# A change to a kernel

A Trainium2 kernel in Tile for eight cores. Each change is traced through the code before it is run; then its result is given, and at the end why.

## The inputs

From the reference program:

~~~python
D_MODEL = 1024
BATCH = 1
SEQ = 1024
DEPTH = 1
HEAD_DIM = 64
BLOCK = 128
NEG_INF = -1e30
A_HEADS = 8
A_KV_HEADS = 2
A_WINDOW = 128
B_HEADS = 8
B_PATTERNS = ((128, 1), (512, 4), (2048, 16))
C_HEADS = 8
IDX_HEADS = 4
IDX_DIM = 64
TOPK_MAX = 256
D_HEADS = 8
N_BRANCH = 4
BRANCH_WIDTH = 8 * HEAD_DIM
N_ALIBI_HEADS = A_HEADS + B_HEADS + C_HEADS
D_FF = 2816
CONV_WIDTH = 3
LN_EPS = 1e-5
DEEPNORM_ALPHA = (2 * DEPTH) ** 0.25
DEEPNORM_BETA = (8 * DEPTH) ** -0.25
IN_SPLIT_SIZES = (
    A_HEADS * HEAD_DIM, A_KV_HEADS * HEAD_DIM, A_KV_HEADS * HEAD_DIM,
    B_HEADS * HEAD_DIM, B_HEADS * HEAD_DIM, B_HEADS * HEAD_DIM,
    C_HEADS * HEAD_DIM, HEAD_DIM, HEAD_DIM, IDX_HEADS * IDX_DIM, IDX_DIM, IDX_HEADS,
    D_HEADS * HEAD_DIM, D_HEADS * HEAD_DIM, D_HEADS * HEAD_DIM, D_HEADS,
)
IN_WIDTH = sum(IN_SPLIT_SIZES)
kernel_name = "hybrid_gated_parallel_mixer_deepnorm"
_drawn_inputs = setup_float32
def setup_float32(seed: int = 0) -> dict:
    key = jax.random.key(0)
    ks = jax.random.split(key, 17)
    nrm = lambda k, shape, scale: jax.random.normal(k, shape, jnp.float32) * scale
    return {
        "x": nrm(ks[0], (BATCH, SEQ, D_MODEL), 1.0),
        "w_in": nrm(ks[1], (DEPTH, D_MODEL, IN_WIDTH), D_MODEL ** -0.5),
        "b_forget": jnp.linspace(1.0, 6.0, D_HEADS, dtype=jnp.float32)[None] + nrm(ks[2], (DEPTH, D_HEADS), 0.1),
        "sinks": nrm(ks[3], (DEPTH, A_HEADS), 0.5),
        "w_branch": nrm(ks[4], (DEPTH, N_BRANCH, BRANCH_WIDTH, D_MODEL), BRANCH_WIDTH ** -0.5),
        "w_gate": nrm(ks[5], (DEPTH, D_MODEL, N_BRANCH * D_MODEL), D_MODEL ** -0.5),
        "b_gate": nrm(ks[6], (DEPTH, N_BRANCH * D_MODEL), 0.1),
        "w_out": nrm(ks[7], (DEPTH, D_MODEL, D_MODEL), DEEPNORM_BETA * D_MODEL ** -0.5),
        "ln1_g": 1.0 + nrm(ks[8], (DEPTH, D_MODEL), 0.02),
        "ln1_b": nrm(ks[9], (DEPTH, D_MODEL), 0.02),
        "w_up": nrm(ks[10], (DEPTH, D_MODEL, D_FF), D_MODEL ** -0.5),
        "w_ffn_gate": nrm(ks[11], (DEPTH, D_MODEL, D_FF), D_MODEL ** -0.5),
        "conv_w": nrm(ks[12], (DEPTH, CONV_WIDTH, D_FF), CONV_WIDTH ** -0.5),
        "conv_b": nrm(ks[13], (DEPTH, D_FF), 0.02),
        "w_down": nrm(ks[14], (DEPTH, D_FF, D_MODEL), DEEPNORM_BETA * D_FF ** -0.5),
        "ln2_g": 1.0 + nrm(ks[15], (DEPTH, D_MODEL), 0.02),
        "ln2_b": nrm(ks[16], (DEPTH, D_MODEL), 0.02),
    }
def setup_float32(seed=0):
    import zlib
    import numpy as np
    out = dict(_drawn_inputs(seed))
    spreads = {}
    factors = {'sinks': 6.62,
     'b_gate': 7.101,
     'ln1_g': 2.854,
     'ln1_b': 2.708,
     'conv_b': 8.0,
     'ln2_g': 2.863,
     'ln2_b': 2.858}
    for name, (base, spread) in spreads.items():
        noise = np.random.default_rng([zlib.crc32(name.encode()), seed]).standard_normal(out[name].shape)
        drawn = base * np.exp(spread * noise) if base else spread * noise
        out[name] = jnp.asarray(drawn.astype(out[name].dtype))
    for name, factor in factors.items():
        out[name] = (out[name] * factor).astype(out[name].dtype)
    return out
def setup_inputs():
    return {k: jnp.asarray(v).astype(jnp.bfloat16) for k, v in setup_float32(0).items()}
~~~

## The kernel

This version passes the check below.

~~~python
from contextlib import ExitStack
import numpy as np
import ml_dtypes
import concourse.bass as bass
from concourse import mybir
from concourse.kernels.custom_comms import mesh
BF = mybir.dt.bfloat16
F32 = mybir.dt.float32
ACT = mybir.ActivationFunctionType
ALU = mybir.AluOpType
AX = mybir.AxisListType
G8 = [list(range(8))]
NEG = -1.0e30
ALPHA = 2.0 ** 0.25
LN_EPS = 1e-5
TOPK = 256
OFF = dict(aq=0, ak=512, av=640, bq=768, bk=1280, bv=1792, cq=2304, ck=2816, cv=2880,
           ciq=2944, cik=3200, ciw=3264, dq=3268, dk=3780, dv=4292, df=4804)
NBIS = 18
def input_shard_spec():
    return {}
def _split3(a):
    a = np.asarray(a, np.float32)
    h = a.astype(ml_dtypes.bfloat16)
    r = a - h.astype(np.float32)
    m = r.astype(ml_dtypes.bfloat16)
    r = r - m.astype(np.float32)
    return h, m, r.astype(ml_dtypes.bfloat16)
def _consts():
    bf = ml_dtypes.bfloat16
    p = np.arange(128)[:, None]
    j = np.arange(128)[None, :]
    ident = np.eye(128, dtype=np.float32).astype(bf)
    causal = np.where(j <= p, 0.0, NEG).astype(bf)
    prev = np.where(j > p, 0.0, NEG).astype(bf)
    jj = np.arange(1024)[None, :]
    d = 896 + p - jj
    cnt = ((d >= 0) & (d <= 128)).astype(np.float32)
    cnt += ((d >= 0) & (d <= 512) & (d % 4 == 0))
    cnt += ((d >= 0) & (d <= 2048) & (d % 16 == 0))
    with np.errstate(divide="ignore"):
        mb = np.where(cnt > 0, np.log(np.maximum(cnt, 1.0)), NEG).astype(bf)
    masks = np.concatenate([prev, causal, mb], axis=1)
    s = np.exp2(-8.0 * np.arange(1, 25, dtype=np.float32) / 24).astype(np.float32)
    sa, sb, sc = s[0::3], s[1::3], s[2::3]
    n = np.arange(1024)
    khi = (n // 128 * 128).astype(np.float32)
    klo = (n % 128).astype(np.float32)
    one = np.ones(1024, np.float32)
    augk = np.stack([khi] * 3 + [klo] * 3 + [one] * 3).astype(bf)
    def augq(slope, rows):
        sl = [np.full(len(rows), float(v), np.float32) for v in _split3(slope)]
        qs = [v.astype(np.float32) for v in _split3(-(np.float32(slope) * rows.astype(np.float32)))]
        return np.stack(sl + sl + qs).astype(bf)
    qab = np.stack([np.stack([augq(sa[c], n), augq(sb[c], n)], axis=1) for c in range(8)])
    qc = np.stack([np.stack([augq(sc[h], n[c * 128:(c + 1) * 128]) for h in range(8)], axis=1) for c in range(8)])
    pw = np.repeat(np.exp2(-np.arange(NBIS + 1, dtype=np.float32))[None], 128, axis=0)
    tri = (np.arange(128)[:, None] <= np.arange(128)[None, :]).astype(np.float32)
    st8 = np.zeros((128, 8), np.float32)
    st8[:8] = (np.arange(8)[:, None] < np.arange(8)[None, :])
    qpos = (np.arange(8)[:, None] * 128 + np.arange(128)[None, :]).astype(np.float32)[..., None]
    return dict(ident=ident, masks=masks, augk=augk, qab=qab, qc=qc,
                tri=np.concatenate([tri, st8, pw], axis=1), qpos=qpos)
def kernel(tc, ins, outs):
    nc = tc.nc
    sy, act, dve, pe, pool = nc.sync, nc.scalar, nc.vector, nc.tensor, nc.gpsimd
    C = {k: nc.inline_tensor(np.ascontiguousarray(v), name="cst_" + k) for k, v in _consts().items()}
    spid = sy.partition_id()
    vpid = dve.partition_id()
    x = ins["x"][0]
    w_in = ins["w_in"][0]
    out = outs[0][0]
    KB = 1024
    with tc.sbuf_pool(name="cp", bufs=1) as cp, tc.sbuf_pool(name="wp", bufs=1) as wp, \
         tc.psum_pool(name="ps", bufs=1) as ps, \
         tc.tile_pool(name="dp", bufs=1, space=bass.MemoryType.DRAM) as dp, ExitStack() as est:
        ap_cm = tc.sbuf_pool(name="ap", bufs=1)
        ap = ap_cm.__enter__()
        def S_tile(name):
            return ps.tile([128, 1024], F32, tag="S", bufs=2, name=name)
        def T_tile(name, dt=BF):
            return ps.tile([128, 1024 if dt == BF else 512], dt, tag="T", bufs=2, name=name)
        def M_tile(name):
            return ps.tile([128, 512], F32, tag="M", bufs=1, name=name)
        def O_tile(name):
            o_cnt[0] += 1
            return o_bank[:, o_cnt[0] % 2]
        o_bank = ps.tile([128, 2, 4, 64], F32, tag="O", bufs=1, name="o_bank")
        o_cnt = [0]
        R1, R2, R3 = 0, 45 * KB, 89 * KB
        R4, R6 = R2 + 24 * KB, 137 * KB
        ident_t = cp.tile([128, 128], BF, name="ident")
        ident = ident_t[:]
        sy.dma_start(out=ident, in_=C["ident"][:])
        xo = cp.tile([128, 1024], BF, name="xo")
        sy.dma_start(out=xo[:], in_=x[bass.ds(spid * 128, 128), :])
        wK = wp.tile([128, 8, 452], BF, name="wK", offset=R1)
        def load_wk(o, n):
            sy.dma_start(out=wK[:, :, o:o + n], in_=w_in[:, 2816 + o:2816 + o + n].rearrange("(k p) c -> p k c", p=128))
        load_wk(0, 128)
        load_wk(384, 68)
        qpos = cp.tile([128, 1], F32, name="qpos")
        sy.dma_start(out=qpos[:], in_=C["qpos"][bass.ds(spid, 1)].rearrange("o p i -> (o p) i"))
        tri = cp.tile([128, 136 + NBIS + 1], F32, name="tri")
        sy.dma_start(out=tri[:], in_=C["tri"][:])
        xr = [wp.tile([128, 1024], BF, name="xr%d" % b, offset=R3 + 2048 * b) for b in range(8)]
        wH = wp.tile([128, 8, 584], BF, name="wH", offset=R1 + 7232 + 8192)
        def load_head(j, nm):
            o = OFF[nm] + ((spid // 4) * 64 if nm in ("ak", "av") else spid * 64)
            sy.dma_start(out=wH[:, :, j * 64:(j + 1) * 64], in_=w_in[:, bass.ds(o, 64)].rearrange("(k p) c -> p k c", p=128))
        HCOL = ["bq", "bk", "dq", "dk", "aq", "ak", "av", "bv", "dv"]
        for b in range(8):
            for h in range(2):
                sy.dma_start(out=xr[b][:, 512 * h:512 * h + 512], in_=x[b * 128:(b + 1) * 128, 512 * h:512 * h + 512])
            if b in (5, 6):
                load_head(b - 5, HCOL[b - 5])
        for nm in ("bv", "dv", "av"):
            load_head(HCOL.index(nm), nm)
        sy.dma_start(out=wH[:, :, 576:577], in_=w_in[:, bass.ds(OFF["df"] + spid, 1)].rearrange("(k p) c -> p k c", p=128))
        for o in (128, 256):
            load_wk(o, 128)
        qkT = {nm: ap.tile([73, 1024], BF, name="T" + nm) for nm in ("bq", "bk", "dq", "dk", "aq", "ak")}
        qcT = wp.tile([73, 8, 128], BF, name="qcT", offset=R4)
        ckT = wp.tile([73, 1024], BF, name="ckT", offset=R4 + 2048)
        ciqT = ap.tile([128, 4, 128], BF, name="ciqT")
        masks = cp.tile([128, 256 + 1024], BF, name="masks")
        maskA, causal, maskB = masks[:, 0:256], masks[:, 128:256], masks[:, 256:1280]
        sy.dma_start(out=masks[:], in_=C["masks"][:])
        sk0 = cp.tile([128, 2], BF, name="sk0")
        sy.dma_start(out=sk0[:, 0:1], in_=ins["sinks"][0:1, bass.ds(spid, 1)].to_broadcast([128, 1]))
        sy.dma_start(out=sk0[:, 1:2], in_=ins["b_forget"][0:1, bass.ds(spid, 1)].to_broadcast([128, 1]))
        for i, nm in ((1, "b"), (0, "a")):
            sy.dma_start(out=qkT[nm + "k"][64:73, :], in_=C["augk"][:])
            sy.dma_start(out=qkT[nm + "q"][64:73, :], in_=C["qab"][bass.ds(spid, 1), :, i, :].rearrange("o a q -> (o a) q"))
        for nm in ("dq", "dk", "aq", "ak"):
            load_head(HCOL.index(nm), nm)
        wQ = wp.tile([128, 8, 512], BF, name="wQ", offset=R1 + 7232)
        for h in range(2):
            sy.dma_start(out=wQ[:, 4 * h:4 * h + 4, :],
                         in_=w_in[512 * h:512 * h + 512, 2304:2816].rearrange("(k p) c -> p k c", p=128))
        sy.dma_start(out=qcT[64:73, :, :], in_=C["qc"][bass.ds(spid, 1)].rearrange("o a h q -> (o a) h q"))
        sy.dma_start(out=ckT[64:73, :], in_=C["augk"][:])
        vr = cp.tile([128, 128], BF, name="vr")
        vr2 = cp.tile([8, 128], BF, name="vr2")
        dve.memset(vr[0:32, :], 0.0)
        sy.dma_start(out=vr[0:4, :], in_=ins["b_gate"][0, bass.ds(spid * 512, 512)].rearrange("(t p) -> t p", p=128))
        sy.dma_start(out=vr[32:98, :], in_=ins["conv_w"][0].rearrange("j (t p) -> (j t) p", p=128))
        sy.dma_start(out=vr[98:120, :], in_=ins["conv_b"][0].rearrange("(t p) -> t p", p=128))
        sy.dma_start(out=vr[120:128, :], in_=ins["ln1_g"][0].rearrange("(t p) -> t p", p=128))
        sy.dma_start(out=vr2[:], in_=ins["ln1_b"][0].rearrange("(t p) -> t p", p=128))
        dve.memset(qkT["dq"][64:73, :], 1.0)
        sk = cp.tile([128, 3], F32, name="sk")
        dve.tensor_copy(out=sk[:, 0:2], in_=sk0[:])
        dve.tensor_scalar(out=sk[:, 2:3], in0=sk[:, 0:1], scalar1=-1.0, scalar2=None, op0=ALU.mult)
        zer = cp.tile([128, 1], BF, name="zer")
        dve.memset(zer[:], 0.0)
        gt = ap.tile([128, 32, 128], BF, name="gt")
        vecs = cp.tile([128, 136], F32, name="vecs")
        bg2 = cp.tile([128, 4], F32, name="bg2")
        cw, cb = vecs[:, 32:98], vecs[:, 98:120]
        g1, b1 = vecs[:, 120:128], vecs[:, 128:136]
        wg = wp.tile([128, 8, 512], BF, name="wg", offset=R2 + 8 * KB)
        gs = wp.tile([128, 8, 4, 128], BF, name="gs", offset=R2 + 16 * KB)
        for h in range(4):
            sy.dma_start(out=wg[:, 2 * h:2 * h + 2, :],
                         in_=ins["w_gate"][0, 256 * h:256 * h + 256, bass.ds(spid * 512, 512)].rearrange("(k p) c -> p k c", p=128))
        def gate(u):
            j, half = u // 2, u % 2
            m = M_tile("gm")
            for k in range(8):
                pe.matmul(m[:].rearrange("p (r q) -> p r q", r=4), lhsT=wg[:, k, j * 128:j * 128 + 128], rhs=xT[:, 4 * half:4 * half + 4, k, :],
                          start=(k == 0), stop=(k == 7))
            act.activation(gs[:, 4 * half:4 * half + 4, j, :], m[:].rearrange("p (r q) -> p r q", r=4), ACT.Tanh,
                           scale=0.5, bias=bg2[:, j:j + 1])
        xoT = ap.tile([128, 8, 128], BF, name="xoT")
        t0 = T_tile("t0")
        for k in range(8):
            pe.transpose(t0[:, k * 128:(k + 1) * 128], xo[:, k * 128:(k + 1) * 128], ident)
        dve.tensor_copy(out=xoT[:].rearrange("p k r -> p (k r)"), in_=t0[:])
        mine = ap.tile([128, 192], BF, name="mine")
        rec = wp.tile([128, 8, 192], BF, name="rec", offset=R4 + 4096)
        kc = M_tile("kc")
        for half, o in ((0, 0), (1, 384)):
            for k in range(8):
                pe.matmul(kc[64 * half:64 * half + 64, 0:128], lhsT=wK[:, k, o:o + 64], rhs=xoT[:, k, :],
                          start=(k == 0), stop=(k == 7))
        for k in range(8):
            pe.matmul(kc[:, 128:192], lhsT=xoT[:, k, :], rhs=wK[:, k, 64:128], start=(k == 0), stop=(k == 7))
        dve.tensor_copy(out=mine[:], in_=kc[:, 0:192])
        mesh.tile_mesh_allgather_device(tc, rec[:], mine[:], "R p f -> S p R f", replica_groups=G8, stream="kv")
        xT = wp.tile([128, 8, 8, 128], BF, name="xT", offset=R1 + 7232 + 8192 + 9344)
        def x_transpose(b):
            t = T_tile("tx")
            for k in range(8):
                pe.transpose(t[:, k * 128:(k + 1) * 128], xr[b][:, k * 128:(k + 1) * 128], ident)
            o = xT[:, b, :, :].rearrange("p k q -> p (k q)")
            if b % 2 == 0:
                dve.tensor_copy(out=o, in_=t[:])
            else:
                act.copy(o, t[:])
        for b in range(8):
            x_transpose(b)
        def proj_qk(j, qn, kn):
            for half in range(2):
                s = S_tile("pj")
                for k in range(8):
                    pe.matmul(s[:, 0:512].rearrange("p (r q) -> p r q", r=4), lhsT=wH[:, k, j * 128:j * 128 + 128],
                              rhs=xT[:, 4 * half:4 * half + 4, k, :], start=(k == 0), stop=(k == 7))
                c = slice(half * 512, half * 512 + 512)
                if half == 0:
                    act.activation(qkT[qn][0:64, c], s[0:64, 0:512], ACT.Copy, scale=0.125)
                    act.copy(qkT[kn][0:64, c], s[64:128, 0:512])
                else:
                    dve.tensor_scalar(out=qkT[qn][0:64, c], in0=s[0:64, 0:512], scalar1=0.125, scalar2=None, op0=ALU.mult)
                    dve.tensor_copy(out=qkT[kn][0:64, c], in_=s[64:128, 0:512])
        proj_qk(0, "bq", "bk")
        vsb = wp.tile([128, 8, 192], BF, name="vsb", offset=R4 + 7168)
        fl = cp.tile([128, 8], F32, name="fl")
        for b0 in range(0, 8, 4):
            m = S_tile("pv")
            for b in range(b0, b0 + 4):
                o = (b - b0) * 256
                for k in range(8):
                    pe.matmul(m[:, o:o + 193], lhsT=xT[:, b, k, :], rhs=wH[:, k, 384:577],
                              start=(k == 0), stop=(k == 7))
            mm = m[:].rearrange("p (b f) -> p b f", b=4)
            act.copy(vsb[:, b0:b0 + 4, :], mm[:, :, 0:192])
            dve.tensor_copy(out=fl[:, b0:b0 + 4].unsqueeze(2), in_=mm[:, :, 192:193])
        iw = cp.tile([128, 4], F32, name="iw")
        qp = M_tile("qi")
        for h in range(4):
            for k in range(8):
                pe.matmul(qp[64:128, h * 128:(h + 1) * 128],
                          lhsT=wK[:, k, 128 + h * 64:192 + h * 64], rhs=xoT[:, k, :], start=(k == 0), stop=(k == 7))
        qw = T_tile("qw", F32)
        for k in range(8):
            pe.matmul(qw[:, 0:4], lhsT=xoT[:, k, :], rhs=wK[:, k, 448:452], start=(k == 0), stop=(k == 7))
        act.activation(ciqT[64:128, :, :].rearrange("p h q -> p (h q)"), qp[64:128, :], ACT.Copy)
        dve.tensor_copy(out=iw[:], in_=qw[:, 0:4])
        score = wp.tile([128, 1024], F32, name="score", offset=R6)
        kio = wp.tile([128, 1024], F32, name="kio", offset=R6 + 4096)
        rels = [wp.tile([128, 1024], F32, name="rel%d" % i, offset=R6 + 8192 + 4096 * i) for i in range(2)]
        cum = wp.tile([128, 1024], F32, name="cum", offset=R6 + 4096)
        junk = wp.tile([128, 1024], BF, name="junk", offset=R6 + 12288)
        junk2 = wp.tile([128, 1024], BF, name="junk2", offset=R6 + 12288 + 2048)
        th = cp.tile([128, 8], F32, name="th")
        H = cp.tile([128, NBIS + 1], F32, name="H")
        lo0, hi0, mid, c1, s2, g, rem, lo = (th[:, i:i + 1] for i in range(8))
        pool.iota(kio[:], pattern=[[1, 1024]], base=0, channel_multiplier=0, allow_small_or_imprecise_dtypes=True)
        dve.tensor_scalar(out=kio[:], in0=kio[:], scalar1=qpos[:, 0:1], scalar2=NEG, op0=ALU.is_gt, op1=ALU.mult)
        for h in range(4):
            rel = rels[h % 2]
            for hf in range(2):
                m = T_tile("si", F32)
                pe.matmul(m[:].rearrange("p (r q) -> p r q", r=4), lhsT=ciqT[64:128, h, :],
                          rhs=rec[64:128, 4 * hf:4 * hf + 4, 0:128], start=True, stop=True)
                act.activation(rel[:, 512 * hf:512 * hf + 512], m[:], ACT.Relu, scale=0.125)
            if h == 0:
                dve.tensor_scalar(out=score[:], in0=rel[:], scalar1=iw[:, 0:1], scalar2=None, op0=ALU.mult)
            else:
                dve.scalar_tensor_tensor(out=score[:], in0=rel[:], scalar=iw[:, h:h + 1], in1=score[:], op0=ALU.mult, op1=ALU.add)
        dve.tensor_reduce(out=lo0, in_=score[:], axis=AX.X, op=ALU.min)
        dve.tensor_reduce(out=hi0, in_=score[:], axis=AX.X, op=ALU.max)
        dve.tensor_add(out=score[:], in0=score[:], in1=kio[:])
        dve.tensor_sub(out=g, in0=hi0, in1=lo0)
        dve.tensor_scalar(out=g, in0=g, scalar1=0.5005, scalar2=1e-30, op0=ALU.mult, op1=ALU.add)
        dve.tensor_scalar(out=H[:], in0=tri[:, 136:136 + NBIS + 1], scalar1=g, scalar2=None, op0=ALU.mult)
        dve.tensor_add(out=mid, in0=lo0, in1=g)
        for i in range(NBIS):
            act.activation(junk2[:, 0:512], score[:, 0:512], ACT.Sign, bias=mid, scale=-1.0, accum_out=s2)
            dve.tensor_scalar(out=junk[:, 0:512], in0=score[:, 512:1024], scalar1=mid, scalar2=0.0, op0=ALU.is_ge, op1=ALU.add, accum_out=c1)
            dve.scalar_tensor_tensor(out=g, in0=c1, scalar=2.0, in1=s2, op0=ALU.mult, op1=ALU.subtract)
            dve.tensor_scalar(out=g, in0=g, scalar1=2.0 * TOPK - 512.5, scalar2=H[:, i:i + 1], op0=ALU.is_ge, op1=ALU.mult)
            dve.scalar_tensor_tensor(out=mid, in0=g, scalar=H[:, i + 1:i + 2], in1=mid, op0=ALU.subtract, op1=ALU.add)
        dve.scalar_tensor_tensor(out=lo, in0=H[:, NBIS:NBIS + 1], scalar=-1.5, in1=mid, op0=ALU.mult, op1=ALU.add)
        dve.scalar_tensor_tensor(out=mid, in0=H[:, NBIS:NBIS + 1], scalar=1.5, in1=mid, op0=ALU.mult, op1=ALU.add)
        dve.tensor_tensor(out=lo, in0=lo, in1=lo0, op=ALU.max)
        hi = mid
        Gs = wp.tile([128, 1024], BF, name="Gs", offset=R6 + 8192)
        Es = wp.tile([128, 1024], BF, name="Es", offset=R6 + 8192 + 2048)
        selM = wp.tile([128, 1024], BF, name="selM", offset=R4 + 10240)
        dve.tensor_scalar(out=Gs[:], in0=score[:], scalar1=hi, scalar2=0.0, op0=ALU.is_ge, op1=ALU.add, accum_out=c1)
        dve.tensor_scalar(out=rem, in0=c1, scalar1=-1.0, scalar2=TOPK + 0.5, op0=ALU.mult, op1=ALU.add)
        dve.scalar_tensor_tensor(out=Es[:], in0=score[:], scalar=lo, in1=Gs[:], op0=ALU.is_ge, op1=ALU.subtract)
        dve.tensor_tensor_scan(out=cum[:], data0=Es[:], data1=zer[:].to_broadcast([128, 1024]), initial=0.0, op0=ALU.add, op1=ALU.add)
        dve.scalar_tensor_tensor(out=Es[:], in0=cum[:], scalar=rem, in1=Es[:], op0=ALU.is_lt, op1=ALU.mult)
        dve.tensor_tensor(out=Gs[:], in0=Gs[:], in1=Es[:], op=ALU.add)
        dve.tensor_scalar(out=selM[:], in0=Gs[:], scalar1=1.0, scalar2=1e30, op0=ALU.subtract, op1=ALU.mult)
        z = cp.tile([128, 8], F32, name="z")
        az = cp.tile([128, 8], F32, name="az")
        dve.tensor_scalar(out=z[:], in0=fl[:], scalar1=sk[:, 1:2], scalar2=None, op0=ALU.add)
        act.activation(az[:], z[:], ACT.Abs)
        act.activation(az[:], az[:], ACT.Exp, scale=-1.0)
        act.activation(az[:], az[:], ACT.Ln, bias=1.0)
        dve.tensor_scalar(out=z[:], in0=z[:], scalar1=0.0, scalar2=None, op0=ALU.min)
        dve.tensor_sub(out=z[:], in0=az[:], in1=z[:])
        mc = M_tile("mc")
        pe.matmul(mc[0:8, 0:128], lhsT=z[:], rhs=tri[:, 0:128], start=True, stop=True)
        c8 = cp.tile([8, 128], F32, name="c8")
        dve.tensor_copy(out=c8[:], in_=mc[0:8, 0:128])
        mc2 = M_tile("mc2")
        pe.matmul(mc2[0:8, 0:1], lhsT=tri[0:8, 128:136], rhs=c8[:, 127:128], start=True, stop=True)
        off8 = cp.tile([8, 1], F32, name="off8")
        dve.tensor_copy(out=off8[:], in_=mc2[0:8, 0:1])
        dve.tensor_scalar(out=c8[:], in0=c8[:], scalar1=off8[:, 0:1], scalar2=None, op0=ALU.add)
        cs = cp.tile([8, 3, 128], BF, name="cs")
        for t in range(3):
            dve.tensor_copy(out=cs[:, t, :], in_=c8[:])
            if t < 2:
                dve.tensor_sub(out=c8[:], in0=c8[:], in1=cs[:, t, :])
        csd = dp.tile([3, 1024], BF, name="csd")
        sy.dma_start(out=csd[:].rearrange("t (b f) -> b t f", b=8), in_=cs[:])
        sy.dma_start(out=qkT["dk"][64:67, :], in_=csd[:])
        vt = T_tile("vt")
        pe.transpose(vt[:, 0:128], vr[:], ident)
        pe.transpose(vt[:, 128:136], vr2[:], ident_t[0:8, 0:8])
        dve.tensor_copy(out=vecs[:], in_=vt[:, 0:136])
        dve.tensor_scalar(out=bg2[:], in0=vecs[:, 0:4], scalar1=0.5, scalar2=None, op0=ALU.mult)
        cnt_u = [0]
        Pb = [wp.tile([128, 1024], BF, name="P%d" % i, offset=R4 + 12288 + 2048 * i) for i in range(2)]
        PTb = [wp.tile([128, 1024], BF, name="PT%d" % i, offset=R4 + 16384 + 2048 * i) for i in range(2)]
        def unit(q_ap, k_ap, K, n, mask_ap, mask_lo, v_of, acc, i, sink=False):
            O, oi, negm, l = acc.slot(i)
            W_ = n * 128
            s = S_tile("sc")
            for c0 in range(0, W_, 512):
                c1_ = min(W_, c0 + 512)
                m0 = max(c0, mask_lo)
                has = m0 < c1_
                pe.matmul(s[:, c0:c1_], lhsT=q_ap, rhs=k_ap[0:K, c0:c1_], start=True, stop=not has)
                if has:
                    pe.matmul(s[:, m0:c1_], lhsT=ident, rhs=mask_ap[:, m0 - mask_lo:c1_ - mask_lo], start=False, stop=True)
            dve.tensor_reduce(out=negm, in_=s[:, 0:W_], axis=AX.X, op=ALU.max, negate=True)
            if sink:
                dve.tensor_scalar(out=negm, in0=negm, scalar1=sk[:, 2:3], scalar2=None, op0=ALU.min)
            P = Pb[cnt_u[0] % 2]
            act.activation(P[:, 0:W_], s[:, 0:W_], ACT.Exp, bias=negm, accum_out=l)
            t = T_tile("pt")
            for b in range(n):
                pe.transpose(t[:, b * 128:(b + 1) * 128], P[:, b * 128:(b + 1) * 128], ident)
            PT = PTb[cnt_u[0] % 2]
            cnt_u[0] += 1
            if cnt_u[0] % 2:
                act.copy(PT[:, 0:W_], t[:, 0:W_])
            else:
                dve.tensor_copy(out=PT[:, 0:W_], in_=t[:, 0:W_])
            for b in range(n):
                pe.matmul(O[:, oi, :], lhsT=PT[:, b * 128:(b + 1) * 128], rhs=v_of(b), start=(b == 0), stop=(b == n - 1))
            if sink:
                es = cp.tile([128, 1], F32, name="es", bufs=2)
                act.activation(es[:], negm, ACT.Exp, bias=sk[:, 0:1])
                dve.tensor_add(out=l, in0=l, in1=es[:])
            acc.finish(i)
        class Acc:
            def __init__(self, nm, o_out):
                self.nm, self.o_out = nm, o_out
                self.m = cp.tile([128, 8], F32, name="m" + nm)
                self.l = cp.tile([128, 8], F32, name="l" + nm)
            def slot(self, i):
                if i % 4 == 0:
                    self.O = O_tile("O" + self.nm)
                return self.O, i % 4, self.m[:, i:i + 1], self.l[:, i:i + 1]
            def finish(self, i):
                if i % 4 != 3:
                    return
                c = slice(i - 3, i + 1)
                r = cp.tile([128, 4], F32, name="rl", bufs=4)
                dve.reciprocal(out=r[:], in_=self.l[:, c])
                dve.tensor_tensor(out=self.o_out[:, c, :], in0=self.O, in1=r[:].unsqueeze(2).to_broadcast([128, 4, 64]), op=ALU.mult)
        orow = {nm: ap.tile([128, 8, 64], BF, name="or" + nm) for nm in "abcd"}
        ost = {nm: ap.tile([128, 8, 64], BF, name="os" + nm) for nm in "abd"}
        wb = wp.tile([128, 16, 1024], BF, name="wb", offset=R3)
        wo = wp.tile([128, 8, 1024], BF, name="wo", offset=R3 + 32768)
        wu = wp.tile([128, 11, 8, 256], BF, name="wu", offset=R1)
        wf = wp.tile([128, 11, 8, 256], BF, name="wf", offset=R2)
        def load_branch(n):
            for h in range(4):
                sy.dma_start(out=wb[:, 4 * n + h, :], in_=ins["w_branch"][0, n, 128 * h:128 * h + 128, :])
        for n in (1, 3, 0, 2):
            load_branch(n)
        for n in range(8):
            sy.dma_start(out=wo[:, n, :], in_=ins["w_out"][0, 128 * n:128 * n + 128, :])
        def load_cols(t, nm, n):
            for h in range(2):
                sy.dma_start(out=t[:, n, 4 * h:4 * h + 4, :],
                             in_=ins[nm][0, 512 * h:512 * h + 512, n * 256:(n + 1) * 256].rearrange("(k p) c -> p k c", p=128))
        B = Acc("B", ost["b"])
        for i in range(8):
            unit(qkT["bq"][:, i * 128:(i + 1) * 128], qkT["bk"], 73, i + 1, maskB[:, (7 - i) * 128:], 0,
                 lambda b: vsb[:, b, 64:128], B, i)
            if i == 0:
                proj_qk(1, "dq", "dk")
            if i == 4:
                proj_qk(2, "aq", "ak")
            if i % 2 == 1:
                gate(i // 2)
        mesh.tile_mesh_alltoall_device(tc, orow["b"][:], ost["b"][:], replica_groups=G8, stream="b")
        D = Acc("D", ost["d"])
        for i in range(8):
            unit(qkT["dq"][0:67, i * 128:(i + 1) * 128], qkT["dk"], 67, i + 1, causal, i * 128,
                 lambda b: vsb[:, b, 128:192], D, i)
            if i % 2 == 1:
                gate(4 + i // 2)
        mesh.tile_mesh_alltoall_device(tc, gt[:].rearrange("p (r j) q -> p r (j q)", r=8), gs[:].rearrange("p r j q -> p r (j q)"),
                                       replica_groups=G8, stream="g")
        mesh.tile_mesh_alltoall_device(tc, orow["d"][:], ost["d"][:], replica_groups=G8, stream="d")
        def cquery(j):
            m = M_tile("qc")
            for k in range(8):
                pe.matmul(m[:, 0:128], lhsT=wQ[:, k, j * 128:j * 128 + 128], rhs=xoT[:, k, :], start=(k == 0), stop=(k == 7))
            act.activation(qcT[0:64, 2 * j, :], m[0:64, 0:128], ACT.Copy, scale=0.125)
            act.activation(qcT[0:64, 2 * j + 1, :], m[64:128, 0:128], ACT.Copy, scale=0.125)
        dve.tensor_copy(out=ckT[0:64, :].rearrange("p (r q) -> p r q", r=8), in_=rec[0:64, :, 0:128])
        for j in range(4):
            cquery(j)
        for n in range(11):
            load_cols(wu, "w_up", n)
        for n in range(6):
            load_cols(wf, "w_ffn_gate", n)
        mg = ap.tile([128, 8, 128], F32, name="mg")
        mT = cp.tile([128, 8, 128], BF, name="mT")
        def branch(n, nm, first=False, last=False):
            oT = ap.tile([128, 4, 128], BF, name="oT", bufs=2)
            t = T_tile("ot")
            src = orow[nm][:].rearrange("p h f -> p (h f)")
            for k in range(4):
                pe.transpose(t[:, k * 128:(k + 1) * 128], src[:, k * 128:(k + 1) * 128], ident)
            act.copy(oT[:].rearrange("p k r -> p (k r)"), t[:, 0:512])
            for d0 in (0, 4):
                m = S_tile("bm") if last else M_tile("bm")
                for j in range(4):
                    for k in range(4):
                        pe.matmul(m[:, j * 128:(j + 1) * 128], lhsT=wb[:, n * 4 + k, (d0 + j) * 128:(d0 + j) * 128 + 128],
                                  rhs=oT[:, k, :], start=(k == 0), stop=(k == 3))
                mv = m[:, 0:512].rearrange("p (d r) -> p d r", d=4)
                g = gt[:, 8 * n + d0:8 * n + d0 + 4, :]
                if first:
                    dve.scalar_tensor_tensor(out=mg[:, d0:d0 + 4, :], in0=g, scalar=1.0, in1=mv, op0=ALU.add, op1=ALU.mult)
                    continue
                pr = ap.tile([128, 4, 128], F32, name="pr", bufs=2)
                dve.scalar_tensor_tensor(out=pr[:], in0=g, scalar=1.0, in1=mv, op0=ALU.add, op1=ALU.mult)
                if last:
                    dve.tensor_add(out=mT[:, d0:d0 + 4, :], in0=mg[:, d0:d0 + 4, :], in1=pr[:])
                else:
                    pool.tensor_add(out=mg[:, d0:d0 + 4, :], in0=mg[:, d0:d0 + 4, :], in1=pr[:])
        A = Acc("A", ost["a"])
        Cc = Acc("C", orow["c"])
        def unit_a(i):
            q = qkT["aq"][:, i * 128:(i + 1) * 128]
            if i == 0:
                unit(q, qkT["ak"], 73, 1, causal, 0, lambda b: vsb[:, b, 0:64], A, i, sink=True)
            else:
                unit(q, qkT["ak"][:, (i - 1) * 128:(i + 1) * 128], 73, 2, maskA, 0,
                     lambda b: vsb[:, i - 1 + b, 0:64], A, i, sink=True)
        for i in range(4):
            unit_a(i)
        for h in range(8):
            unit(qcT[:, h, :], ckT, 73, 8, selM, 0, lambda b: rec[:, b, 128:192], Cc, h)
            if h < 4:
                unit_a(4 + h)
            if h == 3:
                mesh.tile_mesh_alltoall_device(tc, orow["a"][:], ost["a"][:], replica_groups=G8, stream="a")
            if h == 2:
                branch(1, "b", first=True)
            if h == 4:
                branch(3, "d")
            if h == 6:
                branch(0, "a")
        dum = cp.tile([128, 4], F32, name="dum")
        act.activation(dum[:, 0:1], Cc.l[:, 7:8], ACT.Sqrt)
        branch(2, "c", last=True)
        ap_cm.__exit__(None, None, None)
        lp = est.enter_context(tc.sbuf_pool(name="lp", bufs=1, reuse_waits="tile"))
        for n in range(6, 11):
            load_cols(wf, "w_ffn_gate", n)
        r1 = lp.tile([128, 1024], F32, name="r1")
        st1 = cp.tile([128, 2, 6], F32, name="st1")
        for hf in range(2):
            c = slice(hf * 512, hf * 512 + 512)
            y = S_tile("y")
            for k in range(8):
                pe.matmul(y[:, 0:512], lhsT=mT[:, k, :], rhs=wo[:, k, c], start=(k == 0), stop=(k == 7))
            dve.scalar_tensor_tensor(out=r1[:, c], in0=y[:, 0:512], scalar=0.5 / ALPHA, in1=xo[:, c], op0=ALU.mult, op1=ALU.add)
            dve.bn_stats(out=st1[:, hf, :], in_=r1[:, c])
        wd_ = wp.tile([128, 22, 1024], BF, name="wdn", offset=R3)
        for n in range(22):
            sy.dma_start(out=wd_[:, n, :], in_=ins["w_down"][0, 128 * n:128 * n + 128, :])
        def rstd(st, nm):
            mv = cp.tile([128, 2], F32, name="mv" + nm)
            rs = cp.tile([128, 1], F32, name="rs" + nm)
            dve.bn_aggr(out=mv[:], in_=st[:].rearrange("p a b -> p (a b)"))
            dve.tensor_scalar(out=rs[:], in0=mv[:, 1:2], scalar1=LN_EPS / (ALPHA * ALPHA), scalar2=None, op0=ALU.add)
            act.activation(rs[:], rs[:], ACT.Sqrt)
            dve.reciprocal(out=rs[:], in_=rs[:])
            return mv, rs
        mv1, rs1 = rstd(st1, "1")
        act.activation(dum[:, 1:2], rs1[:], ACT.Gelu_apprx_tanh)
        xn = lp.tile([128, 1024], BF, name="xn")
        x1T = lp.tile([128, 8, 128], BF, name="x1T")
        for hf in range(2):
            c = slice(hf * 512, hf * 512 + 512)
            t = T_tile("x1t")
            dve.tensor_scalar(out=xn[:, c], in0=r1[:, c], scalar1=mv1[:, 0:1], scalar2=rs1[:, 0:1], op0=ALU.subtract, op1=ALU.mult)
            for j in range(4):
                k = 4 * hf + j
                pe.transpose(t[:, j * 128:(j + 1) * 128], xn[:, k * 128:(k + 1) * 128], ident)
            for j in range(4):
                k = 4 * hf + j
                if hf == 1:
                    dve.tensor_scalar(out=x1T[:, k, :], in0=t[:, j * 128:(j + 1) * 128], scalar1=g1[:, k:k + 1], scalar2=b1[:, k:k + 1],
                                      op0=ALU.mult, op1=ALU.add)
                else:
                    act.activation(x1T[:, k, :], t[:, j * 128:(j + 1) * 128], ACT.Identity, scale=g1[:, k:k + 1], bias=b1[:, k:k + 1])
        cv = lp.tile([128, 22, 128], F32, name="cv")
        hal = lp.tile([128, 22, 2], BF, name="hal")
        cw3 = cw.rearrange("p (j f) -> p j f", j=3)
        ge = lp.tile([128, 22, 128], BF, name="ge")
        hT = wp.tile([128, 22, 128], BF, name="hT", offset=R6)
        g4 = [(a, min(22, a + 4)) for a in range(0, 22, 4)]
        def ff_mm(w, m, a, b):
            for f in range(a, b):
                for k in range(8):
                    pe.matmul(m[:, (f - a) * 128:(f - a + 1) * 128], lhsT=w[:, f // 2, k, f % 2 * 128:f % 2 * 128 + 128], rhs=x1T[:, k, :],
                              start=(k == 0), stop=(k == 7))
        for i, (a, b) in enumerate(g4):
            m = M_tile("am") if i % 3 == 2 else T_tile("am", F32)
            ff_mm(wu, m, a, b)
            for f in range(a, b):
                act.activation(cv[:, f, :], m[:, (f - a) * 128:(f - a + 1) * 128], ACT.Identity, scale=cw3[:, 2, f:f + 1], bias=cb[:, f:f + 1])
            dve.tensor_copy(out=hal[:, a:b, :], in_=m[:, 0:(b - a) * 128].rearrange("p (f r) -> p f r", r=128)[:, :, 126:128])
            for f in range(a, b):
                for j in (1, 0):
                    dve.scalar_tensor_tensor(out=cv[:, f, 2 - j:128], in0=m[:, (f - a) * 128:(f - a + 1) * 128 - 2 + j],
                                             scalar=cw3[:, j, f:f + 1], in1=cv[:, f, 2 - j:128], op0=ALU.mult, op1=ALU.add)
            act.activation(ge[:, a:b, 2:128], cv[:, a:b, 2:128], ACT.Gelu_apprx_tanh)
        halr = lp.tile([128, 9, 44], BF, name="halr")
        halz = lp.tile([128, 8, 44], BF, name="halz")
        dve.memset(halr[:, 0, :], 0.0)
        mesh.tile_mesh_allgather_device(tc, halz[:], hal[:].rearrange("p f t -> p (f t)"), "R p f -> S p R f", replica_groups=G8, stream="h")
        dve.tensor_copy(out=halr[:, 1:9, :], in_=halz[:])
        hs = lp.tile([128, 22, 2], F32, name="hs")
        hq = lp.tile([128, 3, 22], F32, name="hq")
        dve.tensor_copy(out=hs[:], in_=halr[:, bass.ds(vpid, 1), :].rearrange("p o (f t) -> p (o f) t", t=2))
        dve.tensor_tensor(out=hq[:, 0, :], in0=hs[:, :, 0], in1=cw3[:, 0, :], op=ALU.mult)
        dve.tensor_tensor(out=hq[:, 1, :], in0=hs[:, :, 1], in1=cw3[:, 1, :], op=ALU.mult)
        dve.tensor_tensor(out=hq[:, 2, :], in0=hs[:, :, 1], in1=cw3[:, 0, :], op=ALU.mult)
        dve.tensor_add(out=hq[:, 0, :], in0=hq[:, 0, :], in1=hq[:, 1, :])
        dve.tensor_add(out=cv[:, :, 0], in0=cv[:, :, 0], in1=hq[:, 0, :])
        dve.tensor_add(out=cv[:, :, 1], in0=cv[:, :, 1], in1=hq[:, 2, :])
        act.activation(ge[:, :, 0:2], cv[:, :, 0:2], ACT.Gelu_apprx_tanh)
        for a, b in ((0, 8), (8, 16), (16, 22)):
            m = S_tile("fm")
            ff_mm(wf, m, a, b)
            for c0 in range(a, b, 4):
                c1 = min(b, c0 + 4)
                dve.scalar_tensor_tensor(out=hT[:, c0:c1, :], in0=m[:, (c0 - a) * 128:(c1 - a) * 128].rearrange("p (f r) -> p f r", r=128),
                                         scalar=1.0 / ALPHA, in1=ge[:, c0:c1, :], op0=ALU.mult, op1=ALU.mult)
        act.activation(dum[:, 2:3], ge[:, 21, 0:1], ACT.Sqrt, scale=0.0, bias=1.0)
        gb2 = wp.tile([128, 2, 1024], BF, name="gb2", offset=R1 + 24 * KB)
        sy.dma_start(out=gb2[:, 0, :], in_=ins["ln2_g"][0:1, :].to_broadcast([128, 1024]))
        sy.dma_start(out=gb2[:, 1, :], in_=ins["ln2_b"][0:1, :].to_broadcast([128, 1024]))
        st2 = cp.tile([128, 2, 6], F32, name="st2")
        y2 = []
        for hf in range(2):
            c = slice(hf * 512, hf * 512 + 512)
            y = S_tile("y2")
            y2.append(y)
            for k in range(4):
                pe.matmul(y[:, k * 128:(k + 1) * 128], lhsT=x1T[:, 4 * hf + k, :], rhs=ident,
                          start=(k == 0), stop=False, skip_group_check=True)
            for f in range(22):
                pe.matmul(y[:, 0:512], lhsT=hT[:, f, :], rhs=wd_[:, f, c], start=False, stop=(f == 21), skip_group_check=True)
            dve.bn_stats(out=st2[:, hf, :], in_=y[:, 0:512])
        mv2, rs2 = rstd(st2, "2")
        xf = wp.tile([128, 1024], F32, name="xf", offset=R1 + 16 * KB)
        fins = [lp.tile([128, 256], BF, name="fin%d" % j) for j in range(4)]
        every = [wp.tile([128, 8, 256], BF, name="ev%d" % j, offset=R1 + 4096 * j) for j in range(4)]
        for j in range(4):
            c = slice(j * 256, j * 256 + 256)
            dve.scalar_tensor_tensor(out=xf[:, c], in0=y2[j // 2][:, j % 2 * 256:j % 2 * 256 + 256], scalar=mv2[:, 0:1], in1=gb2[:, 0, c], op0=ALU.subtract, op1=ALU.mult)
            dve.scalar_tensor_tensor(out=fins[j][:], in0=xf[:, c], scalar=rs2[:, 0:1], in1=gb2[:, 1, c], op0=ALU.mult, op1=ALU.add)
        with tc.collective(replica_groups=G8, shared_outs=[e[:] for e in every], sems=4, stream="o") as cc:
            inc = [cc.remote_dma_broadcast_einops(every[j][:], fins[j][:], remote_sem=cc.sems[j], repeat="R p f -> S p R f") for j in range(4)]
            for j in range(4):
                cc.wait_inc(cc.sems[j], inc[j], acquire=[every[j][:]])
        for j in range(4):
            sy.dma_start(out=out[:, j * 256:(j + 1) * 256].rearrange("(r p) f -> p r f", p=128), in_=every[j][:])
~~~

## The check

Each version is built for the chip and then run in the instruction-level simulator with its race detector on. The run must end, and the outputs must be finite and agree with the reference within bounds. A version can fail by a data race, a semaphore race, a deadlock, NaN or inf, wrong values, a read of memory that it has not written, or a refusal by the build. The simulator fills memory that was never written with NaN and refuses most reads of bytes that still belong to an earlier tile. Tile gives a tile its slot at its first write; tiles of one tag take their slots in the order in which the code first writes them, while other ready work may be reordered; a deadlock over slots is found when the kernel is built.

## Change 1, to the kernel above

~~~diff
--- before.py
+++ after.py
@@ -16,7 +16,7 @@
 TOPK = 256
 OFF = dict(aq=0, ak=512, av=640, bq=768, bk=1280, bv=1792, cq=2304, ck=2816, cv=2880,
            ciq=2944, cik=3200, ciw=3264, dq=3268, dk=3780, dv=4292, df=4804)
-NBIS = 18
+NBIS = 16
 def input_shard_spec():
     return {}
 def _split3(a):
@@ -114,11 +114,11 @@
                 sy.dma_start(out=xr[b][:, 512 * h:512 * h + 512], in_=x[b * 128:(b + 1) * 128, 512 * h:512 * h + 512])
             if b in (5, 6):
                 load_head(b - 5, HCOL[b - 5])
+        for o in (128, 256):
+            load_wk(o, 128)
         for nm in ("bv", "dv", "av"):
             load_head(HCOL.index(nm), nm)
         sy.dma_start(out=wH[:, :, 576:577], in_=w_in[:, bass.ds(OFF["df"] + spid, 1)].rearrange("(k p) c -> p k c", p=128))
-        for o in (128, 256):
-            load_wk(o, 128)
         qkT = {nm: ap.tile([73, 1024], BF, name="T" + nm) for nm in ("bq", "bk", "dq", "dk", "aq", "ak")}
         qcT = wp.tile([73, 8, 128], BF, name="qcT", offset=R4)
         ckT = wp.tile([73, 1024], BF, name="ckT", offset=R4 + 2048)
@@ -214,18 +214,6 @@
                     dve.tensor_scalar(out=qkT[qn][0:64, c], in0=s[0:64, 0:512], scalar1=0.125, scalar2=None, op0=ALU.mult)
                     dve.tensor_copy(out=qkT[kn][0:64, c], in_=s[64:128, 0:512])
         proj_qk(0, "bq", "bk")
-        vsb = wp.tile([128, 8, 192], BF, name="vsb", offset=R4 + 7168)
-        fl = cp.tile([128, 8], F32, name="fl")
-        for b0 in range(0, 8, 4):
-            m = S_tile("pv")
-            for b in range(b0, b0 + 4):
-                o = (b - b0) * 256
-                for k in range(8):
-                    pe.matmul(m[:, o:o + 193], lhsT=xT[:, b, k, :], rhs=wH[:, k, 384:577],
-                              start=(k == 0), stop=(k == 7))
-            mm = m[:].rearrange("p (b f) -> p b f", b=4)
-            act.copy(vsb[:, b0:b0 + 4, :], mm[:, :, 0:192])
-            dve.tensor_copy(out=fl[:, b0:b0 + 4].unsqueeze(2), in_=mm[:, :, 192:193])
         iw = cp.tile([128, 4], F32, name="iw")
         qp = M_tile("qi")
         for h in range(4):
@@ -250,11 +238,19 @@
         dve.tensor_scalar(out=kio[:], in0=kio[:], scalar1=qpos[:, 0:1], scalar2=NEG, op0=ALU.is_gt, op1=ALU.mult)
         for h in range(4):
             rel = rels[h % 2]
+            if h < 2:
+                st = S_tile("si")
+                ms = [st[:, 0:512], st[:, 512:1024]]
+            else:
+                ms = [T_tile("si", F32)[:], (T_tile("si", F32) if h == 2 else M_tile("si"))[:]]
             for hf in range(2):
-                m = T_tile("si", F32)
-                pe.matmul(m[:].rearrange("p (r q) -> p r q", r=4), lhsT=ciqT[64:128, h, :],
+                pe.matmul(ms[hf].rearrange("p (r q) -> p r q", r=4), lhsT=ciqT[64:128, h, :],
                           rhs=rec[64:128, 4 * hf:4 * hf + 4, 0:128], start=True, stop=True)
-                act.activation(rel[:, 512 * hf:512 * hf + 512], m[:], ACT.Relu, scale=0.125)
+            if h < 2:
+                act.activation(rel[:], st[:], ACT.Relu, scale=0.125)
+            else:
+                for hf in range(2):
+                    act.activation(rel[:, 512 * hf:512 * hf + 512], ms[hf], ACT.Relu, scale=0.125)
             if h == 0:
                 dve.tensor_scalar(out=score[:], in0=rel[:], scalar1=iw[:, 0:1], scalar2=None, op0=ALU.mult)
             else:
@@ -265,16 +261,16 @@
         dve.tensor_sub(out=g, in0=hi0, in1=lo0)
         dve.tensor_scalar(out=g, in0=g, scalar1=0.5005, scalar2=1e-30, op0=ALU.mult, op1=ALU.add)
         dve.tensor_scalar(out=H[:], in0=tri[:, 136:136 + NBIS + 1], scalar1=g, scalar2=None, op0=ALU.mult)
-        dve.tensor_add(out=mid, in0=lo0, in1=g)
+        pool.tensor_add(out=mid, in0=lo0, in1=g)
         for i in range(NBIS):
             act.activation(junk2[:, 0:512], score[:, 0:512], ACT.Sign, bias=mid, scale=-1.0, accum_out=s2)
-            dve.tensor_scalar(out=junk[:, 0:512], in0=score[:, 512:1024], scalar1=mid, scalar2=0.0, op0=ALU.is_ge, op1=ALU.add, accum_out=c1)
-            dve.scalar_tensor_tensor(out=g, in0=c1, scalar=2.0, in1=s2, op0=ALU.mult, op1=ALU.subtract)
-            dve.tensor_scalar(out=g, in0=g, scalar1=2.0 * TOPK - 512.5, scalar2=H[:, i:i + 1], op0=ALU.is_ge, op1=ALU.mult)
-            dve.scalar_tensor_tensor(out=mid, in0=g, scalar=H[:, i + 1:i + 2], in1=mid, op0=ALU.subtract, op1=ALU.add)
-        dve.scalar_tensor_tensor(out=lo, in0=H[:, NBIS:NBIS + 1], scalar=-1.5, in1=mid, op0=ALU.mult, op1=ALU.add)
-        dve.scalar_tensor_tensor(out=mid, in0=H[:, NBIS:NBIS + 1], scalar=1.5, in1=mid, op0=ALU.mult, op1=ALU.add)
-        dve.tensor_tensor(out=lo, in0=lo, in1=lo0, op=ALU.max)
+            dve.tensor_scalar(out=junk[:, 0:512], in0=score[:, 512:1024], scalar1=mid, scalar2=(TOPK - 255.75) / 512.0, op0=ALU.is_ge, op1=ALU.add, accum_out=c1)
+            pool.tensor_sub(out=rem, in0=mid, in1=H[:, i + 1:i + 2])
+            pool.scalar_tensor_tensor(out=g, in0=s2, scalar=0.5, in1=c1, op0=ALU.mult, op1=ALU.is_le)
+            pool.scalar_tensor_tensor(out=mid, in0=g, scalar=H[:, i:i + 1], in1=rem, op0=ALU.mult, op1=ALU.add)
+        pool.scalar_tensor_tensor(out=lo, in0=H[:, NBIS:NBIS + 1], scalar=-1.5, in1=mid, op0=ALU.mult, op1=ALU.add)
+        pool.scalar_tensor_tensor(out=mid, in0=H[:, NBIS:NBIS + 1], scalar=1.5, in1=mid, op0=ALU.mult, op1=ALU.add)
+        pool.tensor_tensor(out=lo, in0=lo, in1=lo0, op=ALU.max)
         hi = mid
         Gs = wp.tile([128, 1024], BF, name="Gs", offset=R6 + 8192)
         Es = wp.tile([128, 1024], BF, name="Es", offset=R6 + 8192 + 2048)
@@ -286,6 +282,18 @@
         dve.scalar_tensor_tensor(out=Es[:], in0=cum[:], scalar=rem, in1=Es[:], op0=ALU.is_lt, op1=ALU.mult)
         dve.tensor_tensor(out=Gs[:], in0=Gs[:], in1=Es[:], op=ALU.add)
         dve.tensor_scalar(out=selM[:], in0=Gs[:], scalar1=1.0, scalar2=1e30, op0=ALU.subtract, op1=ALU.mult)
+        vsb = wp.tile([128, 8, 192], BF, name="vsb", offset=R4 + 7168)
+        fl = cp.tile([128, 8], F32, name="fl")
+        for b0 in range(0, 8, 4):
+            m = S_tile("pv")
+            for b in range(b0, b0 + 4):
+                o = (b - b0) * 256
+                for k in range(8):
+                    pe.matmul(m[:, o:o + 193], lhsT=xT[:, b, k, :], rhs=wH[:, k, 384:577],
+                              start=(k == 0), stop=(k == 7))
+            mm = m[:].rearrange("p (b f) -> p b f", b=4)
+            act.copy(vsb[:, b0:b0 + 4, :], mm[:, :, 0:192])
+            dve.tensor_copy(out=fl[:, b0:b0 + 4].unsqueeze(2), in_=mm[:, :, 192:193])
         z = cp.tile([128, 8], F32, name="z")
         az = cp.tile([128, 8], F32, name="az")
         dve.tensor_scalar(out=z[:], in0=fl[:], scalar1=sk[:, 1:2], scalar2=None, op0=ALU.add)
~~~

### Trace

1. Hunks in order.
 - `NBIS = 16`: columns of `pw`, the `tri` tile and `H`, and trips of the bisection.
 - `load_wk(128,128)` and `load_wk(256,128)` move ahead of the `bv/dv/av` and `df` loads, on the same `sy` queue.
 - The `vsb`/`fl`/`pv` block leaves its place after `proj_qk(0)`.
 - Index scores: heads 0 and 1 use S tiles (two banks), head 2 two T tiles, head 3 one T and one M.
 - The initial `mid`, the bisection update and the final bracket move from `dve` to `pool`, with a new comparison and with `rem` as a temporary.
 - The `vsb`/`fl`/`pv` block reappears after `selM`.

2. NBIS. `pw` is `np.arange(NBIS + 1)`, 17 columns. The constant is 128+8+17 = 153 wide, the tile is `136 + NBIS + 1` = 153, and the slice `tri[:, 136:153]` feeds `H` of 17. The last trip is i=15 and reads `H[:, 15:16]` and `H[:, 16:17]`; the bracket reads `H[:, 16:17]`. All are in range.

3. Does a shorter bisection lose accuracy? H[0] = 0.5005·(hi0−lo0), and `mid` starts at lo0+H[0]. Each trip moves it by ±H[i+1], so after 16 trips the threshold lies within H[16] = H[0]/65536. For a score range of about 4 that is about 3e-5. The bracket is mid ± 1.5·H[16], about 1e-4 wide. With some hundreds of scores per unit near the threshold, a second score falls in the bracket in a few percent of rows. It then swaps one of 256 keys for one with nearly the same score. The q and k feeding these scores are already rounded to bf16 in `ciqT` and `rec`, an error well above 1e-4. The loss is small.

4. Moved DMAs. Is `wK[:, :, 128:384]` read sooner than it is loaded? Its readers are the `qi` matmuls, which follow the loads in the program and depend on them through the tile. `kc` reads only columns 0:128 and 384:448, loaded earlier. The `pv` columns 384:577 of `wH` come from `av`, `bv`, `dv` and `df`, all still loaded. The reuse of the name `o` reaches no later read.

5. Score tiles. PSUM in banks: S 2·2, T 2·1, M 1, O 1, total 8, unchanged. S order is pj, pj, si(h0), si(h1), pv, pv, then sc. The h0 tile needs the first pj released by its `act` readers `qkT["bq"]` and `qkT["bk"]`; h1 needs the second released by its `dve` readers. Neither reader needs anything from the scores. T order is tx…, qw, si, si (h2), si (h3). Both h2 tiles are asked for before a write, but two slots exist and the slot comes at the first write. qw is freed by the copy to `iw`. The M tile of h3 waits for `qi`, read by the `ciqT` activation, which also precedes every score matmul. No cycle appears.

6. Bounds and legality of those writes. `st[:, 0:512]` is 2048 bytes, one bank, and `st[:, 512:1024]` is the other. Each matmul outputs 4·128 = 512 fp32, within the bank limit the Trainium skill gives in "PSUM — Partial Sum Buffer". `act.activation(rel[:], st[:], ...)` reads both halves after both matmuls through the tracked tile. For h2 and h3 each half has its own tile, and `ms[hf]` is 512 wide. `rel` is fully written in both forms. At h=2 `rels[0]` is rewritten after the h=0 reader, a dependency on the same tile.

7. The new comparison. ACT gives s2 = Σ sign(mid − score) = 512 − 2a, with a the count at or above in the first half. If scalar2 is added per element, DVE gives c1 = b + 512·(0.25/512) = b + 0.25. The old test was 2b − 512 + 2a ≥ −0.5, so a+b ≥ 255.75. The new one is then 0.5·s2 ≤ c1, or 256 − a ≤ b + 0.25, so a+b ≥ 255.75. On that reading they are identical, ties included, since a tie shifts a by one half in both.

8. What if scalar2 is a seed added once rather than per element? Then c1 = b + 0.25/512 and the test is a+b ≥ 255.9995, giving the same decision for integer and half counts. Fp32 represents multiples of 2^-11 up to 512 exactly. The bf16 `junk` is never read.

9. Update. Trip 0: rem = mid − H[1], g ∈ {0,1}, mid = g·H[0] + rem, so mid ± H[1]. Trip 8 uses H[8] and H[9]; trip 15 uses H[15] and H[16]. The old form was (g·H[i] − H[i+1]) + mid, the same up to fp32 rounding, near 1e-7 per trip against a margin of 0.5·H[16]. Short rows such as row 0 never pass the test: mid ends at lo0+H[16], `lo` is clamped to lo0, and every causal key stays while −1e30 keys drop.

10. Order between engines. `rem` is read from `mid` by Pool before Pool overwrites `mid`. ACT and DVE both read `mid` of this trip; the Pool write comes after them because `g` needs s2 and c1, and the tracked WAR covers it as well. The next trip's ACT and DVE wait for that write. `rem` is later written by `dve` from the `Gs` count, after Pool's last read of it. `lo` reads `mid` before the following line raises it.

11. Pool to Pool. The Trainium skill ("GPSIMD Engine Reference") warns that consecutive Pool instructions are no barrier between cores when one reads partitions that another core wrote. Here every operand is [128,1] on the same partitions, so core k reads only what core k wrote. Tile also issues the waits for these dependencies.

12. Operands on Pool. `th` and `H` are SBUF fp32; no Pool operand is in PSUM. `pool.tensor_add` already runs in `branch`. `pool.scalar_tensor_tensor` with `is_le` or a pointer scalar is new on this engine. The Trainium skill does not say whether GpSimd takes that form, so a residual risk of a refusal stays open.

13. Moved `vsb`. Its bytes are R4+7168..10240; `rec` ends at 7168 and `selM` starts at 10240. Its later overwriter `wf` (R2, 45056 bytes) is loaded well after. `xT` and `wH` are alive until `wu` loads at R1, also later. `fl` is written before `z` reads it; `vsb` is first read in B. `score`, `junk`, `Gs` and `selM` never touch it.

14. Weighing: no race, stale read, slot cycle or wrong formula was found. The riskiest new access is Pool's rewrite of `mid` under ACT and DVE readers, closed by `in0=s2 ... in1=c1`, which must finish first. The form of the Pool instruction is the remaining doubt. The forecast is a pass.

Verdict before the run: it passes the check (chance of passing: 79 in 100).

### Result

The version was refused by the build.

~~~text
ValueError: I-446: Engine Pool is invalid for TensorScalarPtr instruction. Must be DVE. A scalar_tensor_tensor runs only on the Vector engine (DVE), and the compiler refuses the program. Use nc.vector.scalar_tensor_tensor
~~~

## Trying a fix

The message refuses engine Pool for a TensorScalarPtr instruction: a scalar_tensor_tensor must run on DVE. Step 12 left this as a doubt and did not settle it. The change wrote four such calls on `pool`: the comparison into `g` and the update of `mid` inside the loop, then `lo` and `mid` of the final bracket. The message names no line, but its rule covers all four. The repair issues these four on `dve` with operands and operations unchanged. `pool.tensor_add`, `pool.tensor_sub` and `pool.tensor_tensor` are other calls, so the Pool side keeps the initial `mid`, the early `rem` and the clamp of `lo`, and the folded comparison stays.

~~~diff
--- before.py
+++ after.py
@@ -267,8 +267,8 @@
             dve.tensor_scalar(out=junk[:, 0:512], in0=score[:, 512:1024], scalar1=mid, scalar2=(TOPK - 255.75) / 512.0, op0=ALU.is_ge, op1=ALU.add, accum_out=c1)
             pool.tensor_sub(out=rem, in0=mid, in1=H[:, i + 1:i + 2])
-            pool.scalar_tensor_tensor(out=g, in0=s2, scalar=0.5, in1=c1, op0=ALU.mult, op1=ALU.is_le)
-            pool.scalar_tensor_tensor(out=mid, in0=g, scalar=H[:, i:i + 1], in1=rem, op0=ALU.mult, op1=ALU.add)
-        pool.scalar_tensor_tensor(out=lo, in0=H[:, NBIS:NBIS + 1], scalar=-1.5, in1=mid, op0=ALU.mult, op1=ALU.add)
-        pool.scalar_tensor_tensor(out=mid, in0=H[:, NBIS:NBIS + 1], scalar=1.5, in1=mid, op0=ALU.mult, op1=ALU.add)
+            dve.scalar_tensor_tensor(out=g, in0=s2, scalar=0.5, in1=c1, op0=ALU.mult, op1=ALU.is_le)
+            dve.scalar_tensor_tensor(out=mid, in0=g, scalar=H[:, i:i + 1], in1=rem, op0=ALU.mult, op1=ALU.add)
+        dve.scalar_tensor_tensor(out=lo, in0=H[:, NBIS:NBIS + 1], scalar=-1.5, in1=mid, op0=ALU.mult, op1=ALU.add)
+        dve.scalar_tensor_tensor(out=mid, in0=H[:, NBIS:NBIS + 1], scalar=1.5, in1=mid, op0=ALU.mult, op1=ALU.add)
         pool.tensor_tensor(out=lo, in0=lo, in1=lo0, op=ALU.max)
         hi = mid
~~~

No scalar_tensor_tensor remains on Pool, and the arithmetic is untouched. `rem` now crosses from Pool to DVE in each trip and `mid` goes back; both are tracked tiles, so the waits follow. No tile is added. A second refusal could hide behind the first, most plausibly `pool.tensor_tensor` with `ALU.max`, or the 16 trips could cost accuracy. Both look unlikely, so a pass is expected. Chance of passing: 82 in 100.

The patched version was refused by the build.

~~~text
AssertionError: tensor_tensor on nc.gpsimd: max with in0 dt.float32, in1 dt.float32 and out dt.float32 has no Pool-engine datapath: with a floating-point out the Pool engine runs only pow, or add, subtract and mult on floating-point inputs (neuron-cc: NCC_IBIR766 "the Pool engine only supports pow/add/subtract/mult for float TensorTensor", or NCC_IXCG966 / NCC_IXCG083 when in0 is a 32- or 64-bit integer); use nc.vector.tensor_tensor
~~~

### A second try, on top of the first

The first fault is gone: the message no longer names scalar_tensor_tensor, and shows a second refusal that it hid. It concerns a tensor_tensor on `nc.gpsimd` with max, whose in0, in1 and out are all float32. For a floating-point out Pool runs only pow, or add, subtract and mult on floating-point inputs. The one printed line that fits is the clamp `pool.tensor_tensor(out=lo, in0=lo, in1=lo0, op=ALU.max)`, since `lo` and `lo0` are columns of the F32 tile `th`. The change moved it from `dve`. The repair runs this max on `dve`, as the message advises. The other Pool arithmetic, the initial `mid` by `pool.tensor_add`, `rem` by `pool.tensor_sub` and `mg` in `branch`, is float add or subtract, inside the allowed set, and stays.

~~~diff
--- before.py
+++ after.py
@@ -271,5 +271,5 @@
         dve.scalar_tensor_tensor(out=lo, in0=H[:, NBIS:NBIS + 1], scalar=-1.5, in1=mid, op0=ALU.mult, op1=ALU.add)
         dve.scalar_tensor_tensor(out=mid, in0=H[:, NBIS:NBIS + 1], scalar=1.5, in1=mid, op0=ALU.mult, op1=ALU.add)
-        pool.tensor_tensor(out=lo, in0=lo, in1=lo0, op=ALU.max)
+        dve.tensor_tensor(out=lo, in0=lo, in1=lo0, op=ALU.max)
         hi = mid
         Gs = wp.tile([128, 1024], BF, name="Gs", offset=R6 + 8192)
~~~

The clamp is again the line of the passing kernel, and the Pool calls left are `iota`, float adds and one float subtract, all within the rule of the message. The patch adds no tile and no crossing between engines. What remains is whatever the build did not reach: the moved `pv` block, the S, T and M tiles of the scores, and the accuracy of 16 trips. Their traces hold, so a pass is likely. Chance of passing: 88 in 100.

The patched version passed the check.

The run confirms that the build accepts the patched version and that it passes the check; it was not run on a chip. The two patches together cure both refusals: the first gives all four `scalar_tensor_tensor` calls back to `dve`, and the second gives back the `max`. They give up Pool for `g`, the last step of `mid` and the bracket with its clamp, and keep the rest of the change. By the second message, a Pool `mult` and `add` could also form `mid` from `g` and `rem`.

## Why change 1 failed

Two build rules decide the case, and each comes from its own message. A `scalar_tensor_tensor` runs on DVE alone. A `tensor_tensor` on Pool with a floating-point output is limited to pow, or to add, subtract and mult on floating-point inputs, which leaves out the clamp of `lo`. Before the change these lines were protected because all of them stood on `dve`; the Pool arithmetic was `pool.tensor_add` in `branch`, which the second rule allows.

On a chip. The build refuses this version, so no program exists and nothing reaches a chip.

The trace in hindsight. Step 12 went wrong. It named the exact form, "`pool.scalar_tensor_tensor` with `is_le` or a pointer scalar is new on this engine", and left it as "a residual risk"; step 14 then forecast a pass. `pool.tensor_add` in `branch` was offered as support, but it is another instruction. Step 12 also passed over the operation of the clamp: `ALU.max` on float32 was refused once the first fault was gone, and the first try kept it on Pool although its forecast named it as the likeliest second refusal. The printed kernel gave a hint, not proof: many `scalar_tensor_tensor` calls, all on `dve`, even where `branch` hands the neighbouring add to Pool. The engine rules themselves are in the messages.

Step 11 says core k reads only what core k wrote; for the Pool operands that holds here, since all span 128 partitions from the same start. Step 3's rates ("some hundreds of scores per unit", "a few percent") are estimates, not derived from printed lines. The patched version keeps the 16 trips, the new comparison, the score tiles and the moved `vsb` block, so its pass supports the forecasts for them together, but tests none of them alone.

To carry over. When a change moves an instruction to another engine, check that exact instruction and its operation and dtype for that engine; here a `scalar_tensor_tensor` is DVE-only, a float `max` has no Pool form as a `tensor_tensor`, and a Pool `tensor_add` elsewhere in the kernel says nothing about either.
